# A change to a kernel

A Trainium2 kernel in raw Bass. Each change is traced through the code before it is run; then its result is given, and at the end why.

## The inputs

From the reference program:

~~~python
D_MODEL = 1024
BATCH = 1
SEQ = 512
DEPTH = 2
N_MIXERS = 2
PLE_DIM = 256
CONV_DIM = D_MODEL
CONV_WIDTH = 31
HEAD_DIM = 64
HEADS_PER_GROUP = 8
DILATION_GROUPS = ((128, 1), (512, 4), (2048, 16))
N_GROUPS = len(DILATION_GROUPS)
QKV_DIM = N_GROUPS * HEADS_PER_GROUP * HEAD_DIM
ATTN_OUT_DIM = HEADS_PER_GROUP * HEAD_DIM
BLOCK = 128
ROPE_THETA = 500000.0
ROT_DIM = HEAD_DIM // 4
EPS = 1e-6
NEG_INF = -1e30
N_CONV_LAYERS = (DEPTH + 1) // 2
N_ATTN_LAYERS = DEPTH // 2
OUT_SCALE = (2.0 * DEPTH) ** -0.5
PLE_SCALE = 0.5
DEPTH_2 = 1
CHUNK = 64
ATT_HEADS = 8
ATT_KV_HEADS = 2
ATT_HEAD_DIM = 64
IDX_HEADS = 8
IDX_HEAD_DIM = 64
TOPK_MAX = 256
Q_BLOCK = 128
MLSTM_HEADS = 4
MLSTM_QK_DIM = 64
MLSTM_V_DIM = 128
CONV_WIDTH_2 = 4
MIX_A = ATT_HEADS * ATT_HEAD_DIM
MIX_B = MLSTM_HEADS * MLSTM_V_DIM
D_FF = 2816
D_IN = sum(SPLIT_WIDTHS)
_drawn_inputs = setup_inputs
def setup_inputs(seed=0):
    out = dict(first_inputs(seed))
    for name, value in second_inputs(seed + 1).items():
        if name != "x":
            out[name + "_2"] = value
    return out
def setup_inputs(seed=0):
    import zlib
    import numpy as np
    out = dict(_drawn_inputs(seed))
    spreads = {}
    factors = {'norm_g': 7.191,
     'conv_dw_b': 5.406,
     'conv_ln_g': 8.0,
     'conv_ln_b': 8.0,
     'attn_q_norm': 8.0,
     'attn_k_norm': 8.0,
     'ple_norm_g': 33.731,
     'ffn1_norm_2': 5.276,
     'mix_norm_2': 3.849,
     'q_norm_2': 94.389,
     'k_norm_2': 92.637,
     'idx_k_norm_2': 112.232,
     'conv_b_2': 28.871,
     'b_i_2': 200.0,
     'b_f_2': 39.472,
     'm_head_norm_2': 64.0,
     'ffn2_norm_2': 23.702}
    for name, (base, spread) in spreads.items():
        noise = np.random.default_rng([zlib.crc32(name.encode()), seed]).standard_normal(out[name].shape)
        drawn = base * np.exp(spread * noise) if base else spread * noise
        out[name] = __import__('jax').numpy.asarray(drawn.astype(out[name].dtype))
    for name, factor in factors.items():
        out[name] = (out[name] * factor).astype(out[name].dtype)
    return out
~~~

## The kernel

This version passes the check below. Parts that the changes do not touch are left out, as marked.

~~~python
from collections import defaultdict
from contextlib import ExitStack, contextmanager
import numpy as np
import concourse.bass as bass
from concourse import mybir
P = 128
S = 512
D = 1024
KC = D // P
RING = 4
AHEAD = 2
EPS = 1e-6
NEG = -1e30
TAKEN = -3e38
CONV_W = 31
D_FF = 2816
FF = D_FF // P
HEAD = 64
GROUPS = 3
# ... lines 20 to 26 left out
ACT = mybir.ActivationFunctionType
AX = mybir.AxisListType
PARAMS = {}
# ... lines 30 to 42 stand in the diff
TILES0 = [sum(TILES[:n]) for n in range(15)]
READ0 = [4 + sum(READS[:n]) for n in range(15)]
LAST = 14
# ... lines 46 to 54 left out
class Counts:
    def __init__(self):
        self.n, self.rate, self.i = defaultdict(int), {}, None
    def at(self, sem, off=0):
        v = self.n.get(sem, 0) + off
        if self.i is not None and self.rate.get(sem, 0):
            if v <= 0 and not isinstance(sem, str):
                raise ValueError(f"a wait in a loop against {v}: {sem.name}")
            return self.i * self.rate[sem] + v
        return v
    def up(self, sem, by=1):
        self.n[sem] = self.n.get(sem, 0) + by
        return self.at(sem)
    @contextmanager
    def repeat(self, eng, times, rates):
        before = dict(self.n)
        self.rate = rates
        with eng.Fori(0, times) as i:
            self.i = i
            yield i
        self.i = None
        made = {s: v - before.get(s, 0) for s, v in self.n.items() if v != before.get(s, 0)}
        if made != {s: r for s, r in rates.items() if r}:
            raise ValueError("rates: " + str({(s if isinstance(s, str) else s.name): r for s, r in made.items()}))
        for s, r in made.items():
            self.n[s] = before.get(s, 0) + r * times
# ... lines 81 to 87 stand in the diff
HEAD_SUMS = {2: ("c", 0), 3: ("c", 2), 4: ("h", 0), 5: ("c", 3), 6: ("c", 4), 7: ("h", 1), 8: ("c", 5),
             10: ("h", 2), 13: ("h", 3)}
# ... lines 90 to 94 left out
FILL_NO = {u: n for n, u in enumerate(FILL)}
SIGMOIDS_AT = 9
TIMES = {"chunk": 4 * len(QK_TILES), "unit": 4 * UNITS}
def build(nc, weights, x_in, ple_in, pos_in, params_in, consts_in, masks_in, out, spill):
    ctx = ExitStack()
    with ctx:
        def sb(name, shape, dt=F32):
            return ctx.enter_context(nc.sbuf_tensor(name, shape, dt))
        def sem(name):
            return ctx.enter_context(nc.semaphore(name))
# ... lines 105 to 116 left out
        rs = sb("rs", [P, S])
        rx = sb("rx", [P, S])
        ps = ctx.enter_context(nc.psum_tensor("ps", [P, 8, S], F32))
        def const(name, n=P):
            return con[:, CONSTS[name]:CONSTS[name] + n]
        def col(name, j=0, n=1):
            return par[:, PARAMS[name] + j:PARAMS[name] + j + n]
        ident = const("ident")
        ones = const("ones")
        head_ones = const("head_ones")
        def scope(*specs):
            with ExitStack() as s:
                return [s.enter_context(nc.sbuf_tensor(n, sh, dt)) for n, sh, dt in specs]
        with ExitStack() as s_first:
            ex, at_C, at_S = [s_first.enter_context(nc.sbuf_tensor(n, [P, S], F32)) for n in ("ex", "at_C", "at_S")]
            G_hi, G_lo, pl_P1 = scope(("G_hi", [P, KC, S], F32R), ("G_lo", [P, KC, S], F32R),
                                      ("pl_P1", [P, KC, S], F32))
            with ExitStack() as s_conv:
                cv_Y, cv_G, pl_raw, pl_hi, pl_lo = [s_conv.enter_context(nc.sbuf_tensor(n, [P, m, S], dt)) for n, m, dt in (
                    ("cv_Y", KC, F32), ("cv_G", KC, F32), ("pl_raw", 4, F32), ("pl_hi", 4, F32R), ("pl_lo", 4, F32R))]
                cv_sg, cv_a, cv_yh, cv_yl, cv_acc = scope(
                    ("cv_sg", [P, 2, S], F32), ("cv_a", [P, 2, S], F32), ("cv_yh", [P, 2, PAD + S], F32R),
                    ("cv_yl", [P, 2, PAD + S], F32R), ("cv_acc", [P, 2, S], F32))
# ... lines 140 to 148 stand in the diff
        mid_hi, mid_lo = scope(("mid_hi", [P, FF, S], F32R), ("mid_lo", [P, FF, S], F32R))
        m_hi, m_lo = scope(("m_hi", [P, KC, S], F32R), ("m_lo", [P, KC, S], F32R))
        with ExitStack() as s_mix:
            def keep(n, sh, dt):
                return s_mix.enter_context(nc.sbuf_tensor(n, sh, dt))
            yb_hi, yb_lo = keep("yb_hi", [P, 4, S], F32R), keep("yb_lo", [P, 4, S], F32R)
            IW = keep("IW", [P, NQ, 8], F32)
# ... lines 156 to 160 left out
            with ExitStack() as s_ml:
                ml_U, ml_k, ml_m, ml_h, ml_EB, ml_cT = [s_ml.enter_context(nc.sbuf_tensor(n, sh, F32)) for n, sh in (
# ... lines 163 to 178 left out
        read_out = sem("read_out")
# ... lines 180 to 191 left out
        var_done = sem("var_done")
# ... lines 193 to 196 left out
        rs_done = sem("rs_done")
        tmp_done = sem("tmp_done")
        split_hi = sem("split_hi")
        split_lo = sem("split_lo")
# ... lines 201 to 208 stand in the diff
        e_done = sem("e_done")
        p_done = sem("p_done")
        t_done = sem("t_done")
        pt_done = sem("pt_done")
        o_done = sem("o_done")
        v_turned = sem("v_turned")
        v_copied = sem("v_copied")
# ... lines 216 to 218 left out
        angles_used = sem("angles_used")
# ... lines 220 to 237 left out
        def begin(k, stage):
            k.n[tile_done], k.n[read_out] = TILES0[stage], READ0[stage]
        def stage_end(eng, own, k, stage):
            for s, v in k.n.items():
                if v and s not in (tile_done, read_out, "prep", "tile") and s not in landed:
                    if followed.setdefault((stage, s), v) != v:
                        raise ValueError(f"stage {stage}, {own}: {s.name} {v}, others {followed[stage, s]}")
            if stage not in BARRIERS:
                return
            eng.drain().then_inc(ended[own], 1)
            k.up(ended[own])
# ... lines 249 to 254 stand in the diff
            return ds_U[:, m - 2, :], "q_norm2"
        def mix_out(s_):
# ... lines 257 to 280 left out
        def attention_over(k, chunk=(), unit=()):
            for kind, sems in (("chunk", chunk), ("unit", unit)):
# ... lines 283 to 286 left out
        def chunk(t, j):
            return t[:, bass.ds(j, 1), :]
        def flat(ap):
            return ap.rearrange("p a b -> p (a b)")
# ... lines 291 to 308 left out
            sp.wait_ge(stored, 16 * KC)
        @block.gpsimd
# ... lines 311 to 328 stand in the diff
            k = Counts()
            k.up(x_summed)
            def link(instr):
                instr.then_inc(act_chain, 1)
                act.wait_ge(act_chain, k.up(act_chain))
            def copy(out_ap, in_ap):
                return act.activation(out_ap, in_ap, ACT.Copy)
            def prep():
# ... lines 337 to 341 left out
                copy(w_hi[:, s, :], w_raw[:, s, :]).then_inc(hi_done, 1)
# ... lines 343 to 353 left out
            def guess(bank, scale, made=None, times=1):
                made = x_totalled if made is None else made
                act.wait_ge(made, k.up(made, times))
                if k.n.get(r0_done, 0):
                    act.wait_ge(rs_done, k.at(r0_done))
                link(act.activation(r0[:, :], ps[:, bank, :], ACT.Ln, bias=col("eps"), scale=scale))
                act.activation(r0[:, :], r0[:, :], ACT.Exp, scale=-0.5).then_inc(r0_done, 1)
                k.up(r0_done)
            def guess_var():
                act.wait_ge(var_done, k.up(var_done))
                link(act.activation(r0[:, :], var[:, :], ACT.Ln))
                act.activation(r0[:, :], r0[:, :], ACT.Exp, scale=-0.5).then_inc(r0_done, 1)
                k.up(r0_done)
            def square_x(m, n=1):
                act.wait_ge(x_summed, k.at(x_summed))
                if k.n.get(r0_done, 0):
                    act.wait_ge(rs_done, k.at(r0_done))
# ... lines 371 to 374 left out
            def new_x(m, n, hi, gain, made):
                act.wait_ge(made, k.up(made))
                square_x(m, n)
                if hi is not None:
                    for j in range(m, m + n):
                        act.activation(hi[:, j, :], X[:, j, :], ACT.Copy, scale=col(gain, j)).then_inc(split_hi, 1)
                        k.up(split_hi)
            def split(dst, src_slot=None, src=None):
                act.wait_ge(tmp_done, k.up(tmp_done))
                copy(dst, tmp[:, src_slot, :] if src is None else src).then_inc(split_hi, 1)
# ... lines 385 to 450 left out
            for c in range(KC):
# ... lines 452 to 458 left out
                copy(cv_yh[:, c % 2, PAD:PAD + S], cv_a[:, c % 2, :]).then_inc(y_hi, 1)
# ... lines 460 to 471 left out
            def projected(t):
                act.wait_ge(tile_done, k.up(tile_done))
                for q in range(2):
# ... lines 475 to 477 left out
                    copy(dst, src).then_inc(read_out, 1)
# ... lines 479 to 487 left out
            for c in range(KC):
                act.wait_ge(n_done, k.up(n_done))
# ... lines 490 to 511 left out
            def angles(u):
                if u == 6:
                    act.wait_ge(angles_done, 2)
                    act.activation(at_S[:, :], at_C[:, :], ACT.Sin).then_inc(angles_used, 1)
                    act.wait_ge(angles_used, 1)
                    act.activation(at_C[:, :], rp[:, 4, :], ACT.Sin).then_inc(angles_used, 1)
# ... lines 518 to 520 left out
            ple(H_hi, "norm_g1")
            stage_end(act, "act", k, 3)
            begin(k, 4)
# ... lines 524 to 529 stand in the diff
                    if c < 4:
                        prep()
# ... lines 532 to 545 stand in the diff
                    if v is not None:
                        pair = c if j else a
                        act.wait_ge(v_turned, GROUPS * pair + v + 1)
                        copy(at_V[:, 3 * (pair % 2) + v, :], ps[:, 1, :]).then_inc(v_copied, 1)
                    if c < 4 and j - 1 in SUM_SLOT:
# ... lines 551 to 554 left out
                    if c < 4:
                        k.up(tile_done)
                        k.up(read_out)
                        if j == 9:
                            act.wait_ge(read_out, k.at(read_out))
                            act.activation(at_SG[:, c % 2, :], at_SG[:, c % 2, :], ACT.Silu).then_inc(gated, 1)
                            k.up(gated)
                            logs()
                        elif j % 3 == 2:
                            pass
                        else:
                            act.wait_ge(tile_done, k.at(tile_done))
# ... lines 567 to 572 stand in the diff
            stage_end(act, "act", k, 4)
            begin(k, 5)
            act.dma_start(pl_P1[:, :, :], spill).then_inc(restored, 16)
# ... lines 576 to 591 left out
            for t in range(13):
                if t == 2:
                    act.wait_ge(small_turned, 1)
                    act.activation(IW[:, :, :], ps[:, 4, :].rearrange("p (b r) -> p b r", r=P)[:, :, 0:8],
                                   ACT.Copy, scale=(HEAD ** -0.5) * (8 ** -0.5)).then_inc(small_copied, 1)
# ... lines 597 to 600 left out
                    act.activation(ml_m[:, 0, :], ml_m[:, 0, :], ACT.Ln, bias=1.0).then_inc(logs_done, 1)
# ... lines 602 to 604 left out
                if 0 <= t - 4 < MH:
# ... lines 606 to 608 left out
                    copy(ml_k[:, h, :], ps[0:HEAD, 7, :]).then_inc(qk_copied, 1)
# ... lines 610 to 612 left out
                if t == 10:
                    act.wait_ge(small_turned, 2)
                    copy(ml_cT[:, :, :], ps[:, 4, 0:16].rearrange("p (b h) -> p b h", h=4)).then_inc(small_copied, 1)
                if t == 12:
                    act.wait_ge(v_turned, V0 + 1)
                    copy(ml_U[:, 4, :], ps[:, 5, :]).then_inc(v_copied, 1)
# ... lines 619 to 622 left out
                copy(first_out(t), ps[:, bank_of(k.n["prep"] - AHEAD - 1), :]).then_inc(read_out, 1)
# ... lines 624 to 627 left out
                if t >= 10:
                    n = P * (t - 8)
                    for h in range(8):
                        act.wait_ge(pe_out, k.up(pe_out))
                        if h >= 2 or t > 10:
                            act.wait_ge(dve_out, k.up(dve_out))
# ... lines 634 to 637 left out
            for s_ in range(15):
                h, phase = divmod(s_, 3)
                if s_ < 3:
                    act.wait_ge(v_turned, V0 + s_ + 2)
                    copy(ml_U[:, 5 + s_, :], ps[:, 5 if s_ == 0 else 7, :]).then_inc(v_copied, 1)
# ... lines 643 to 645 left out
                if phase == 1 and h < MH:
# ... lines 647 to 651 left out
                    for b in range(NQ):
                        at = key_block(b)
                        last = act.activation(ml_E[:, at.start:at.start + P], ml_NMd[:, b, :], ACT.Exp,
                                              bias=ml_cT[:, b, h:h + 1])
                        if b < NQ - 1:
                            last = act.activation(ml_E[:, at.start + P:at.stop], ml_NM[:, P * (b + 1):S], ACT.Exp,
                                                  bias=ml_cT[:, b, h:h + 1])
# ... lines 659 to 683 left out
            def exps(u):
                n = P * (units[u][2] + 1)
                act.wait_ge(m_done, k.up(m_done))
                act.activation(ds_P[:, u % 2, 0:n], ds_P[:, u % 2, 0:n], ACT.Exp, bias=ds_st[:, u, 1:2],
                               accum_out=ds_st[:, u, 2:3]).then_inc(e_done, 1)
# ... lines 689 to 749 left out
        def _(dve):
            k = Counts()
            k.up(x_summed)
            def link(instr):
                instr.then_inc(dve_chain, 1)
                dve.wait_ge(dve_chain, k.up(dve_chain))
# ... lines 756 to 886 left out
            for c in range(KC):
# ... lines 888 to 891 left out
                for n, t in enumerate(DVE_TAPS[c]):
                    w = col("taps", 32 * c + CONV_W - 1 - t)
                    acc = cv_acc[:, n % 2, t:S]
                    if n == 0:
                        instr = dve.tensor_scalar(acc, a, w, col("taps", 32 * c + CONV_W), ALU.mult, ALU.add)
                    elif n == 1:
                        instr = dve.tensor_scalar(acc, a[:, 0:S - t], w, None, ALU.mult)
                    else:
                        dve.wait_ge(dve_chain, k.at(dve_chain, -1))
                        instr = dve.scalar_tensor_tensor(acc, a[:, 0:S - t], w, acc, ALU.mult, ALU.add)
                    instr.then_inc(dve_chain, 1)
# ... lines 903 to 914 left out
                dve.tensor_tensor(cv_Y[:, c, :], cv_acc[:, 0, :], ps[:, 5, :], ALU.add).then_inc(y_done, 1)
# ... lines 916 to 920 left out
            for c in range(KC):
                dve.scalar_tensor_tensor(cv_Y[:, c, :], ps[:, 6, :], -1.0 / D, cv_Y[:, c, :], ALU.mult, ALU.add)\
                    .then_inc(n_done, 1)
# ... lines 924 to 943 left out
            def angles(u):
# ... lines 945 to 949 left out
                if u in (2, 4):
                    dst, turn = ((at_C[:, :], 0.0), (rp[:, 4, :], 0.25))[u == 4]
# ... lines 952 to 955 left out
                if u in (3, 5):
                    dst, shift = ((at_C[:, :], 0.0), (rp[:, 4, :], float(np.pi / 2)))[u == 5]
                    link(dve.tensor_scalar(dst, dst, shift, None, ALU.add))
                    for turn_part in TURN[1:]:
                        link(dve.scalar_tensor_tensor(dst, n, -turn_part, dst, ALU.mult, ALU.add))
# ... lines 961 to 963 left out
            begin(k, 3)
            ple(pl_P0, H_hi, H_lo, "norm_g1")
# ... lines 966 to 974 stand in the diff
                dve.wait_ge(o_done, UNITS * (a + 1))
                dve.wait_ge(gated, silus + a + 1)
                dve.tensor_tensor(tmp[:, 0, :].rearrange("p (l r) -> p r l", r=4),
                                  ps[:, 6, :].rearrange("p (r l) -> p r l", r=4),
                                  at_SG[:, a % 2, :].rearrange("p (l r) -> p r l", r=4), ALU.mult)\
                    .then_inc(tmp_done, 1)
                k.up(tmp_done)
                split(at_Yl[:, a, :], tmp[:, 0, :], at_Yh[:, a, :])
            silus = k.n[gated]
            k.up(gated, 4)
            for c in range(5):
                a = c - 1
# ... lines 987 to 1006 stand in the diff
                        prep()
                        if c == 0 and j == 0:
# ... lines 1009 to 1014 left out
                        if j == 9:
                            dve.tensor_tensor(at_SG[:, c % 2, :], ps[:, 0, :], rx[:, :], ALU.mult).then_inc(read_out, 1)
                        elif j % 3 == 2:
                            dve.tensor_tensor(at_vT, ps[:, 0, :], rx[:, :], ALU.mult).then_inc(read_out, 1)
# ... lines 1019 to 1027 stand in the diff
            attention_over(k, unit=(s_done, m_done, e_done, p_done, t_done, o_done))
            stage_end(dve, "dve", k, 4)
            begin(k, 5)
# ... lines 1031 to 1066 left out
            def index_scores(b):
                acc = allowed(b)
                for h in range(8):
                    dve.wait_ge(act_out, k.up(act_out))
                    if h == 0:
                        instr = dve.tensor_scalar(acc, ds_P[:, 0, 0:P * (b + 1)], IW[:, b, 0:1], None, ALU.mult)
                    else:
                        instr = dve.scalar_tensor_tensor(acc, ds_P[:, h % 2, 0:P * (b + 1)], IW[:, b, h:h + 1], acc,
                                                         ALU.mult, ALU.add)
                    instr.then_inc(dve_out, 1)
                    dve.wait_ge(dve_out, k.up(dve_out))
                link(dve.tensor_tensor(acc[:, b * P:(b + 1) * P], acc[:, b * P:(b + 1) * P], const("diag_block"), ALU.add))
            for t in range(13):
                prep()
                dve.wait_ge(read_out, k.up(read_out))
                if t == 0:
# ... lines 1083 to 1086 left out
                    dve.tensor_scalar(ml_g[:, 1, :], ml_g[:, 1, :], par[0:4, PARAMS["b_f"]:PARAMS["b_f"] + 1],
                                      None, ALU.add).then_inc(gates_in, 1)
                if 1 <= t <= MH:
# ... lines 1090 to 1092 left out
                    link(dve.tensor_scalar(ml_h[:, :], ml_U[:, h, :], col("conv2", 4 * h + 3), col("conv2_b", h),
                                           ALU.mult, ALU.add))
                    for tap in (1, 2, 3):
                        instr = dve.scalar_tensor_tensor(ml_h[:, tap:S], ml_U[:, h, 0:S - tap],
# ... lines 1097 to 1113 left out
                    dve.scalar_tensor_tensor(ds_kvi[:, 1, :], ds_kvi[:, 1, :], col("idx_norm"), rs[:, :], ALU.mult,
                                             ALU.mult).then_inc(n_done, 1)
# ... lines 1116 to 1121 left out
            for s_ in range(15):
# ... lines 1123 to 1130 left out
                if phase == 1 and h < MH:
                    dve.wait_ge(max_copied, h + 1)
                    for b in range(NQ):
                        instr = dve.tensor_tensor(ml_NMd[:, b, :], ml_NM[:, b * P:(b + 1) * P],
# ... lines 1135 to 1155 left out
                        link(dve.scalar_tensor_tensor(tmp[:, 0, :], ml_h[:, :], col("m_head", m), rs[:, :],
                                                      ALU.mult, ALU.mult))
# ... lines 1158 to 1242 left out
        def _(pe):
            k = Counts()
            k.up(x_summed)
            def tile(groups, arriving=None, room=None):
                s = k.n.get("tile", 0) % RING
                k.up("tile")
                pe.wait_ge(lo_done, k.up(lo_done))
                for bank, first, last, blocks in groups:
                    if room is not None and bank in room:
                        pe.wait_ge(read_out, room[bank])
                    for n, (b, x_hi, x_lo) in enumerate(blocks):
                        if arriving is not None:
                            pe.wait_ge(split_lo, arriving[n])
                        wh = w_hi[:, s, b * P:(b + 1) * P]
                        wl = w_lo[:, s, b * P:(b + 1) * P]
                        for q, (w, x) in enumerate(((wh, x_hi), (wh, x_lo), (wl, x_hi))):
                            mm = pe.matmul(ps[:, bank, :], w, x, start=first and n == 0 and q == 0,
                                           stop=last and n == len(blocks) - 1 and q == 2)
                mm.then_inc(tile_done, 1)
# ... lines 1262 to 1269 left out
            def pair(hi, lo, arriving=None):
# ... lines 1271 to 1302 left out
            def up():
                for u in range(2):
                    pe.wait_ge(read_out, k.at(read_out, -1))
                    tile([(bank_of(k.n["tile"]), True, True, blocks(H_hi, H_lo))], None if u else arrivals())
                    if u == 0:
                        norm()
                    tile([(bank_of(k.n["tile"]), True, True, blocks(H_hi, H_lo))])
                    k.up(read_out)
                with k.repeat(pe, FF // 2 - 1, {"tile": 4, lo_done: 4, read_out: 2}):
                    for u in range(2):
                        pair(H_hi, H_lo)
                k.up(split_lo, FF)
            begin(k, 0)
            pe.wait_ge(con_loaded, 16)
            for q in range(4):
                pe.wait_ge(sq_done, k.up(sq_done))
                for j in range(2):
                    mm = pe.matmul(ps[:, 7, :], ones, (sq, tmp)[q % 2][:, j, :], start=q + j == 0, stop=q + j == 4)
                mm.then_inc(sq_used, 1)
# ... lines 1322 to 1348 left out
            pe.wait_ge(dve_out, k.up(dve_out))
# ... lines 1350 to 1357 left out
            pe.matmul(ps[:, 6, :], ones, cv_Y[:, KC - 1, :], start=False, stop=True,
                      skip_group_check=True).then_inc(pe_out, 1)
# ... lines 1360 to 1368 left out
            pe.wait_ge(rs_done, k.at(rs_done))
# ... lines 1370 to 1376 left out
            k.up(split_lo, KC)
# ... lines 1378 to 1380 left out
            stage_end(pe, "pe", k, 3)
            begin(k, 4)
# ... lines 1383 to 1389 stand in the diff
                    if c < 4:
                        first = c == 0 and j == 0
                        pe.wait_ge(read_out, k.at(read_out, -1 if first else 0))
                        tile([(0, True, True, blocks(H_hi, H_lo))], arrivals() if first else None)
                        k.up(read_out)
                        if first:
# ... lines 1396 to 1453 stand in the diff
            attention_over(k, unit=(s_done, m_done, p_done, t_done, pt_done, o_done), chunk=(r0_done, rs_done, n_done))
            k.up(split_lo, 4)
            stage_end(pe, "pe", k, 4)
            begin(k, 5)
            for m in range(4):
                pe.wait_ge(read_out, k.at(read_out, -1))
                tile([(2 * (m % 2) + n, True, True, blocks(at_Yh, at_Yl, n=4, first=4 * n)) for n in range(2)])
# ... lines 1461 to 1475 left out
            def turn_values(h, bank):
                pe.wait_ge(read_out, k.at(read_out, -1))
                if h:
                    pe.wait_ge(v_copied, V0 + h)
                for b in range(NQ):
                    mm = pe.transpose(ps[:, bank, b * P:(b + 1) * P], ml_U[:, 4 + h, b * P:(b + 1) * P], ident)
                mm.then_inc(v_turned, 1)
            norm()
            k.up(split_lo, KC)
            for t in range(13):
                single(H_hi, H_lo, None if t else arrivals(), READ0[9] - 3 + bank_of(k.n["tile"]) if t < 4 else 0)
                if t == 1:
                    pe.wait_ge(read_out, k.at(read_out, -1))
                    for b in range(NQ):
                        mm = pe.transpose(ps[:, 4, b * P:(b + 1) * P], ml_sm[:, b * P:(b + 1) * P], ident)
                    mm.then_inc(small_turned, 1)
# ... lines 1492 to 1506 left out
                if t == 9:
                    pe.wait_ge(rs_done, k.at(rs_done))
                    pe.wait_ge(gates_done, 1)
                    for b in range(NQ):
                        mm = pe.transpose(ps[:, 4, 4 * b:4 * b + 4], ml_g[:, 0, b * P:(b + 1) * P], ident[0:4, 0:4])
                    mm.then_inc(small_turned, 1)
                if t >= 11:
                    turn_values(t - 11, 5)
                if t >= 10:
                    b = t - 9
                    if t == 10:
                        pe.wait_ge(read_out, k.at(read_out, -1))
                        pe.wait_ge(n_done, k.up(n_done))
                        pe.wait_ge(qk_copied, MH)
                    for h in range(8):
                        if h >= 2 or b > 1:
                            pe.wait_ge(act_out, k.up(act_out))
                        rows = slice(HEAD * (h % 2), HEAD * (h % 2) + HEAD)
                        pe.matmul(ps[:, 6 + h % 2, 0:P * (b + 1)], ds_U[rows, 4 + h // 2, b * P:(b + 1) * P],
                                  ds_kvi[rows, 1, 0:P * (b + 1)], start=True, stop=True).then_inc(pe_out, 1)
# ... lines 1527 to 1529 left out
            for s_ in range(15):
# ... lines 1531 to 1537 left out
                if phase == 0 and h < MH:
# ... lines 1539 to 1543 left out
                    for n in range(2):
                        mm = pe.matmul(ps[:, 5 - n, :],
# ... lines 1546 to 1548 left out
                if phase == 1 and h < MH:
                    pe.wait_ge(max_copied, h + 1)
                    pe.wait_ge(qk_copied, MH)
                    for b in range(NQ):
                        mm = pe.matmul(flat(ps[:, 4:7, :])[:, key_block(b)], ml_k[:, h, b * P:(b + 1) * P],
                                       ml_U[0:HEAD, h, b * P:S], start=True, stop=True)
                    mm.then_inc(kq_made, 1)
                if phase == 2 and h < MH:
                    if h:
                        pe.wait_ge(h_done, h)
                    for b in range(NQ):
                        pe.wait_ge(kq_done, NQ * h + b + 1)
                        for bank, w in ((2, ml_U[:, 4 + h, b * P:(b + 1) * P]), (3, ones)):
                            mm = pe.matmul(ps[:, bank, P * b:S], w, ml_E[:, key_block(b)], start=b == 0,
                                           stop=b == NQ - 1, skip_group_check=True)
                    mm.then_inc(sums_made, 1)
                if s_ == 9:
                    pe.wait_ge(rs_done, k.at(rs_done))
                    pe.wait_ge(read_out, k.at(read_out, -1))
                    for b in range(NQ):
                        mm = pe.transpose(ps[:, 7, b * P:(b + 1) * P], ds_kvi[:, 2, b * P:(b + 1) * P], ident)
# ... lines 1570 to 1681 left out
def _arrays(x, p, positions, norm_g, conv_w_in, conv_dw, conv_dw_b, conv_ln_g, conv_ln_b, conv_w_out, attn_w_in,
# ... lines 1683 to 1688 left out
    at = [0]
# ... lines 1690 to 1694 left out
        return np.stack([_tiles(a), _tiles(b)], axis=1).reshape(-1, P, a.shape[0])
# ... lines 1696 to 1720 left out
    put(np.stack([t[n] for c in range(4) for n in [s + 4 * g + c for g in range(3) for s in (0, 12, 24)] + [36 + c]]))
# ... lines 1722 to 1726 left out
        w, np.cumsum([512, 128, 128, 512, 64, 8, 512, 512, 4, 4, 512, D]), axis=1)
# ... lines 1728 to 1744 left out
    def param(name, v):
        params[:v.shape[0], PARAMS[name]:PARAMS[name] + v.shape[1]] = v
    param("norm_g0", _cols(norm_g[0]))
    param("norm_g1", _cols(norm_g[1]))
    param("ple_g0", _cols(ple_norm_g[0]))
    param("ple_g1", _cols(ple_norm_g[1]))
    taps = np.concatenate([conv_dw[0], conv_dw_b[0][None]])
    param("taps", taps.reshape(32, KC, P).transpose(2, 1, 0).reshape(P, -1))
    param("ln_g", _cols(conv_ln_g[0]))
    param("ln_b", _cols(conv_ln_b[0]))
# ... lines 1755 to 1760 stand in the diff
    param("conv2_b", _cols(conv_b_2[0]))
    param("m_head", _cols(m_head_norm_2[0]))
    param("ffn2", _cols(ffn2_norm_2[0]))
    param("b_i", b_i_2[0][:, None])
    param("b_f", b_f_2[0][:, None])
    inv = (1.0 / (f(500000.0) ** (np.arange(0, 16, 2, dtype=f) / f(16)))).astype(f)
    freq = np.zeros(HEAD, f)
    freq[0:16] = np.tile(inv, 2)
    param("inv_freq", np.tile(freq, 2)[:, None])
    param("eps", np.full((P, 1), EPS, f))
# ... lines 1771 to 1783 stand in the diff
    res = np.arange(4)[None, :, None]
    key = np.arange(S)[None, None, :]
    dist = 4 * lq + res - key
    near = (dist >= 0) & (dist <= 128)
    lk = np.arange(P)[None, None, :]
    same = np.broadcast_to(lq >= lk, (P, 4, P))
    masks = np.where(np.concatenate([near, same, same & ((lq - lk) % 4 == 0)], axis=2), f(0), f(NEG)).astype(f)
# ... lines 1791 to 1797 left out
~~~

## The check

Each version is built for the chip and then run in the instruction-level simulator with its race detector on. The run must end, and the outputs must be finite and agree with the reference within bounds. A version can fail by a data race, a semaphore race, a deadlock, NaN or inf, wrong values, a read of memory that it has not written, or a refusal by the build. The simulator fills memory that was never written with NaN and refuses most reads of bytes that still belong to an earlier tile.

## Change 1, to the kernel above

~~~diff
--- before.py
+++ after.py
@@ -30,13 +30,13 @@
 _at = 0
 for _name, _n in (("norm_g0", 8), ("norm_g1", 8), ("ple_g0", 8), ("ple_g1", 8), ("taps", 8 * 32), ("ln_g", 8),
                   ("ln_b", 8), ("q_norm", 1), ("k_norm", 1), ("ffn1", 8), ("mix", 8), ("q_norm2", 1),
-                  ("k_norm2", 1), ("idx_norm", 1), ("conv2", 4 * 4), ("conv2_b", 4), ("m_head", 4), ("ffn2", 8),
+                  ("k_norm2", 1), ("idx_norm", 1), ("q_pair", 1), ("k_pair", 1), ("turn", 1), ("conv2", 4 * 4), ("conv2_b", 4), ("m_head", 4), ("ffn2", 8),
                   ("b_i", 1), ("b_f", 1), ("inv_freq", 1), ("eps", 1), ("w_mq", 4 * 64), ("w_mk", 4 * 64)):
     PARAMS[_name] = _at
     _at += _n
 NPARAM = _at
-CONSTS = {"ident": 0, "ones": 128, "head_ones": 256, "rot": 384, "diag_block": 512, "diag_causal": 640}
-NCONST = 768
+CONSTS = {"ident": 0, "ones": 128, "head_ones": 256, "diag_block": 384, "diag_causal": 512}
+NCONST = 640
 N_TILES = 32 + 4 + 8 + 8 + 40 + 4 + 8 + (2 * FF + 24) + 40 + 8 + 8 + (2 * FF + 24)
 READS = (8, 8, 8, 8, 40, 4, 8, FF, 8, 28, 16, 4, 8, FF, 8)
 TILES = (32, 4, 8, 8, 40, 4, 8, 2 * FF, 24, 28, 16, 4, 8, 2 * FF, 24)
@@ -81,7 +81,6 @@
 SLOTS = 10
 QK_TILES = (0, 1, 3, 4, 6, 7)
 SUM_SLOT = {t + 1: n for n, t in enumerate(QK_TILES)}
-ROT_SLOT = {t + 2: n for n, t in enumerate(QK_TILES)}
 V_SLOT = {3 * g + 3: g for g in range(GROUPS)}
 UNITS = 8
 IDX_TILE = 5
@@ -140,9 +139,9 @@
                 pl_P0, pl_half = scope(("pl_P0", [P, KC, S], F32), ("pl_half", [P, 4, S], F32))
             _, _, _, rp = scope(("rp_Y", [P, KC, S], F32), ("rp_G", [P, KC, S], F32), ("rp_raw", [P, 4, S], F32),
                                 ("rp", [P, 5, S], F32))
-            (at_raw, at_ab, at_mask, at_G, at_SG, at_Sm, at_PT, at_st, at_Yh, at_Yl, at_V) = scope(
-                ("at_raw", [P, 12, S], F32), ("at_ab", [P, 2, S], F32), ("at_mask", [P, 4, 768], F32),
-                ("at_G", [P, 4, P], F32), ("at_SG", [P, 2, S], F32),
+            (at_raw, at_pair, at_mask, at_T, at_SG, at_Sm, at_PT, at_st, at_Yh, at_Yl, at_V) = scope(
+                ("at_raw", [P, 12, S], F32), ("at_pair", [P, 2, S], F32), ("at_mask", [P, 4, 768], F32),
+                ("at_T", [P, 2, S], F32), ("at_SG", [P, 2, S], F32),
                 ("at_Sm", [P, 768], F32), ("at_PT", [P, 768], F32), ("at_st", [P, 4, 4], F32),
                 ("at_Yh", [P, 4, S], F32R), ("at_Yl", [P, 4, S], F32R), ("at_V", [P, 6, S], F32))
             at_vT = tmp[:, 1, :]
@@ -201,8 +200,7 @@
         act_out = sem("act_out")
         dve_out = sem("dve_out")
         pe_out = sem("pe_out")
-        pool_out = sem("pool_out")
-        rot_done = sem("rot_done")
+        pair_loaded = [sem(f"pair_loaded{i}") for i in range(2)]
         n_done = sem("n_done")
         s_done = sem("s_done")
         m_done = sem("m_done")
@@ -249,6 +247,10 @@
             for other in ended:
                 if other != own:
                     eng.wait_ge(ended[other], k.up(ended[other]))
+        def unit_home(a, u):
+            if a == 3 and u % 2:
+                return 0, at_raw[:, 0:2, :].rearrange("p a s -> p (a s)")[:, 0:768]
+            return 2, at_Sm[:, :]
         def dsa_chunk(m):
             if m < 2:
                 return ds_kvi[:, m, :], ("k_norm2", "idx_norm")[m]
@@ -311,18 +313,6 @@
         def _(pool):
             k = Counts()
             for stage in BARRIERS:
-                if stage == 4:
-                    begin(k, 4)
-                    pool.wait_ge(angles_used, 2)
-                    for n in range(TIMES["chunk"]):
-                        c, m = divmod(n, len(QK_TILES))
-                        pool.wait_ge(read_out, k.at(read_out, 10 * c + QK_TILES[m] + 1))
-                        if n:
-                            pool.wait_ge(rot_done, n)
-                        for which, table in enumerate((at_C, at_S)):
-                            instr = pool.tensor_tensor(at_ab[:, which, :], at_raw[:, 6 * (c % 2) + m, :], table[:, :],
-                                                       ALU.mult)
-                        instr.then_inc(pool_out, 1)
                 stage_end(pool, "pool", k, stage)
         @block.scalar
         def _(act):
@@ -524,6 +514,7 @@
             act.wait_ge(spilled, 32)
             act.dma_start(at_mask[:, :, :], masks_in).then_inc(mask_loaded, 16)
             k.up(dve_out)
+            normed = k.n[n_done]
             for c in range(5):
                 a = c - 1
                 for j in range(SLOTS):
@@ -532,14 +523,17 @@
                         if c == 0 and j == 0:
                             logs()
                             guess(4, 1.0 / D)
-                    if a >= 0 and 0 <= j - 2 < UNITS:
-                        act.wait_ge(t_done, UNITS * a + j - 1)
-                        copy(at_PT[:, :], flat(ps[:, 4:6, :])[:, 0:768]).then_inc(pt_done, 1)
-                    if a >= 0 and 0 <= j - 1 < UNITS:
-                        act.wait_ge(m_done, UNITS * a + j)
-                        st = at_st[:, (j - 1) % 4, :]
-                        act.activation(at_Sm[:, :], at_Sm[:, :], ACT.Exp, bias=st[:, 1:2], accum_out=st[:, 2:3])\
-                            .then_inc(e_done, 1)
+                    for step in ((1, 2) if c == 4 else (2, 1)):
+                        if a < 0 or not 0 <= j - step < UNITS:
+                            continue
+                        if step == 2:
+                            act.wait_ge(t_done, UNITS * a + j - 1)
+                            copy(at_PT[:, :], flat(ps[:, 4:6, :])[:, 0:768]).then_inc(pt_done, 1)
+                        else:
+                            act.wait_ge(m_done, UNITS * a + j)
+                            st, probs = at_st[:, (j - 1) % 4, :], unit_home(a, j - 1)[1]
+                            act.activation(probs, probs, ACT.Exp, bias=st[:, 1:2], accum_out=st[:, 2:3])\
+                                .then_inc(e_done, 1)
                     v = V_SLOT.get(j - 1) if c < 4 else None
                     if j == 0 and a >= 0:
                         v = GROUPS - 1
@@ -567,6 +561,15 @@
                             raw = at_raw[:, 6 * (c % 2) + QK_TILES.index(j), :]
                             copy(raw, ps[:, 0, :]).then_inc(read_out, 1)
                             act.wait_ge(read_out, k.at(read_out))
+                            n = len(QK_TILES) * c + QK_TILES.index(j)
+                            if n == 0:
+                                act.wait_ge(dve_out, k.at(dve_out))
+                            if n >= 2:
+                                act.wait_ge(n_done, normed + n - 1)
+                            for h in range(2):
+                                for to, of in ((0, 8), (8, 0)):
+                                    act.dma_start(at_pair[h * HEAD + to:h * HEAD + to + 8, n % 2, :],
+                                                  raw[h * HEAD + of:h * HEAD + of + 8, :])                                        .then_inc(pair_loaded[n % 2], 16)
                             square(raw)
             split(at_Yh[:, 3, :], 0)
             attention_over(k, unit=(m_done, e_done, t_done, pt_done, o_done), chunk=(n_done,))
@@ -966,9 +969,14 @@
             stage_end(dve, "dve", k, 3)
             begin(k, 4)
             dve.wait_ge(spilled, 32)
-            for j, gain in enumerate(("q_norm", "k_norm")):
-                dve.tensor_scalar(at_G[:, 2 * j, :], ident, col(gain), None, ALU.mult)
-                dve.tensor_scalar(at_G[:, 2 * j + 1, :], const("rot"), col(gain), None, ALU.mult)
+            dve.wait_ge(angles_used, 2)
+            dve.memset(at_pair[:, :, :], 0.0)
+            for j in range(2):
+                link(dve.tensor_tensor(at_st[:, 0, j:j + 1], col(("q_pair", "k_pair")[j]), col("turn"), ALU.mult))
+            dve.tensor_scalar(at_T[:, 0, :], at_C[:, :], col("k_norm"), None, ALU.mult)
+            dve.tensor_scalar(at_T[:, 1, :], at_S[:, :], at_st[:, 0, 1:2], None, ALU.mult)
+            link(dve.tensor_scalar(at_C[:, :], at_C[:, :], col("q_norm"), None, ALU.mult))
+            link(dve.tensor_scalar(at_S[:, :], at_S[:, :], at_st[:, 0, 0:1], None, ALU.mult))
             dve.drain().then_inc(dve_out, 1)
             k.up(dve_out)
             def gate(a):
@@ -987,20 +995,15 @@
                 for j in range(SLOTS):
                     if c < 4 and j - 1 in SUM_SLOT:
                         head_var(1)
-                    if j == 0 and a >= 0 or c < 4 and j - 1 in ROT_SLOT:
-                        pair, n = (c, ROT_SLOT[j - 1]) if j else (a, len(QK_TILES) - 1)
-                        dve.wait_ge(rot_done, len(QK_TILES) * pair + n + 1)
-                        dve.tensor_tensor(at_raw[:, 6 * (pair % 2) + n, :], ps[:, 7, :], rs[:, :], ALU.mult)\
-                            .then_inc(n_done, 1)
-                        dve.wait_ge(n_done, k.up(n_done))
                     if a >= 0 and 0 <= j - 1 < UNITS:
                         u = j - 1
                         st = at_st[:, u % 4, :]
                         if u == 0 and a == 0:
                             dve.wait_ge(mask_loaded, 16)
                         dve.wait_ge(s_done, UNITS * a + u + 1)
+                        bank, probs = unit_home(a, u)
                         link(dve.tensor_tensor_reduce(
-                            out=at_Sm[:, :], in0=flat(ps[:, 2:4, :])[:, 0:768], in1=at_mask[:, u % 4, :],
+                            out=probs, in0=flat(ps[:, bank:bank + 2, :])[:, 0:768], in1=at_mask[:, u % 4, :],
                             scale=HEAD ** -0.5, scalar=TAKEN, op0=ALU.add, op1=ALU.max, accum_out=st[:, 0:1]))
                         dve.tensor_scalar(st[:, 1:2], st[:, 0:1], -1.0, None, ALU.mult).then_inc(m_done, 1)
                     if c < 4:
@@ -1019,9 +1022,18 @@
                     if a >= 0 and 0 <= j - 1 < UNITS:
                         dve.wait_ge(e_done, UNITS * a + u + 1)
                         link(dve.reciprocal(st[:, 3:4], st[:, 2:3]))
-                        dve.tensor_scalar(at_Sm[:, :], at_Sm[:, :], st[:, 3:4], None, ALU.mult).then_inc(p_done, 1)
+                        dve.tensor_scalar(probs, probs, st[:, 3:4], None, ALU.mult).then_inc(p_done, 1)
                     if c < 4 and j - 1 in SUM_SLOT:
                         head_newton()
+                        n = SUM_SLOT[j - 1]
+                        raw, pair = at_raw[:, 6 * (c % 2) + n, :], at_pair[:, n % 2, :]
+                        even, odd = ((at_C[:, :], at_S[:, :]), (at_T[:, 0, :], at_T[:, 1, :]))[n % 2]
+                        dve.wait_ge(pair_loaded[n % 2], 64 * (3 * c + n // 2 + 1))
+                        dve.tensor_tensor(pair, pair, odd, ALU.mult)
+                        link(dve.tensor_tensor(raw, raw, even, ALU.mult))
+                        link(dve.tensor_tensor(raw, raw, pair, ALU.add))
+                        dve.tensor_tensor(raw, raw, rs[:, :], ALU.mult).then_inc(n_done, 1)
+                        dve.wait_ge(n_done, k.up(n_done))
                     if j == 0 and a >= 1:
                         gate(a - 1)
             gate(3)
@@ -1383,7 +1395,51 @@
             k.up(dve_out)
             k.up(r0_done)
             k.up(rs_done)
-            normed, sums, gated_out = k.n[n_done], k.n[rs_done], k.n[split_lo]
+            normed, gated_out = k.n[n_done], k.n[split_lo]
+            def unit_scores(a, j):
+                if a < 0 or j >= UNITS:
+                    return
+                rows, r = slice(HEAD * (j // 4), HEAD * (j // 4) + HEAD), j % 4
+                if j == 0:
+                    pe.wait_ge(n_done, normed + len(QK_TILES) * (a + 1))
+                elif a < 3:
+                    pe.wait_ge(m_done, UNITS * a + j)
+                elif j == 1:
+                    pe.wait_ge(read_out, k.at(read_out))
+                    pe.wait_ge(v_copied, GROUPS * 4)
+                    pe.wait_ge(var_done, 4 * len(QK_TILES))
+                else:
+                    pe.wait_ge(m_done, UNITS * a + j - 1)
+                bank = unit_home(a, j)[0]
+                q = 6 * (a % 2)
+                pe.matmul(ps[:, bank, :], at_raw[rows, q, r:S:4], at_raw[rows, q + 1, :], start=True, stop=True)
+                for g in (1, 2):
+                    mm = pe.matmul(ps[:, bank + 1, (g - 1) * P:g * P], at_raw[rows, q + 2 * g, r:S:4],
+                                   at_raw[rows, q + 2 * g + 1, r:S:4], start=True, stop=True)
+                mm.then_inc(s_done, 1)
+            def unit_values(a, j):
+                if 0 <= j - 2 < UNITS:
+                    u = j - 2
+                    rows, r = slice(HEAD * (u // 4), HEAD * (u // 4) + HEAD), u % 4
+                    if u == 0:
+                        pe.wait_ge(v_copied, GROUPS * (a + 1))
+                        if a:
+                            pe.wait_ge(split_lo, gated_out + a)
+                    pe.wait_ge(pt_done, UNITS * a + u + 1)
+                    for b in (4, 5, 0, 1, 2, 3):
+                        g, v = (0, b) if b < 4 else (b - 3, r)
+                        q0, q1 = (0, P) if b >= 4 else (32 * b, min(32 * b + 64, P))
+                        mm = pe.matmul(ps[rows, 6, r * P + q0:r * P + q1],
+                                       at_V[:, 3 * (a % 2) + g, v * P + rows.start:v * P + rows.stop],
+                                       at_PT[:, b * P + q0:b * P + q1], start=b == 4, stop=b == 3,
+                                       skip_group_check=True)
+                    mm.then_inc(o_done, 1)
+                if 0 <= j - 1 < UNITS:
+                    pe.wait_ge(p_done, UNITS * a + j)
+                    for b in range(6):
+                        mm = pe.transpose(ps[:, 4 + b // 4, (b % 4) * P:(b % 4 + 1) * P],
+                                          at_Sm[:, b * P:(b + 1) * P], ident)
+                    mm.then_inc(t_done, 1)
             for c in range(5):
                 a = c - 1
                 for j in range(SLOTS):
@@ -1396,58 +1452,23 @@
                             pe.wait_ge(x_summed, k.at(x_summed))
                             pe.matmul(ps[:, 4, :], ones, var[:, :], start=True, stop=True).then_inc(x_totalled, 1)
                             k.up(x_totalled)
-                            pe.wait_ge(dve_out, k.at(dve_out))
-                    if c < 4 and j in ROT_SLOT:
-                        n = len(QK_TILES) * c + ROT_SLOT[j]
-                        pe.wait_ge(pool_out, n + 1)
-                        if n:
-                            pe.wait_ge(n_done, normed + n)
-                        for which in range(2):
-                            mm = pe.matmul(ps[:, 7, :], at_G[:, 2 * (n % 2) + which, :], at_ab[:, which, :],
-                                           start=which == 0, stop=which == 1)
-                        mm.then_inc(rot_done, 1)
-                    if a >= 0 and 0 <= j - 2 < UNITS:
-                        u = j - 2
-                        rows, r = slice(HEAD * (u // 4), HEAD * (u // 4) + HEAD), u % 4
-                        if u == 0:
-                            pe.wait_ge(v_copied, GROUPS * (a + 1))
-                            if a:
-                                pe.wait_ge(split_lo, gated_out + a)
-                        pe.wait_ge(pt_done, UNITS * a + u + 1)
-                        for b in range(6):
-                            g, v = (0, b) if b < 4 else (b - 3, r)
-                            mm = pe.matmul(ps[rows, 6, r * P:(r + 1) * P],
-                                           at_V[:, 3 * (a % 2) + g, v * P + rows.start:v * P + rows.stop],
-                                           at_PT[:, b * P:(b + 1) * P], start=b == 0, stop=b == 5)
-                        mm.then_inc(o_done, 1)
-                    if a >= 0 and 0 <= j - 1 < UNITS:
-                        pe.wait_ge(p_done, UNITS * a + j)
-                        for b in range(6):
-                            mm = pe.transpose(ps[:, 4 + b // 4, (b % 4) * P:(b % 4 + 1) * P],
-                                              at_Sm[:, b * P:(b + 1) * P], ident)
-                        mm.then_inc(t_done, 1)
-                    if a >= 0 and j < UNITS:
-                        rows, r = slice(HEAD * (j // 4), HEAD * (j // 4) + HEAD), j % 4
-                        if j == 0:
-                            pe.wait_ge(n_done, normed + len(QK_TILES) * (a + 1))
-                        elif UNITS * a + j:
-                            pe.wait_ge(m_done, UNITS * a + j)
-                        q = 6 * (a % 2)
-                        pe.matmul(ps[:, 2, :], at_raw[rows, q, r:S:4], at_raw[rows, q + 1, :], start=True, stop=True)
-                        for g in (1, 2):
-                            mm = pe.matmul(ps[:, 3, (g - 1) * P:g * P], at_raw[rows, q + 2 * g, r:S:4],
-                                           at_raw[rows, q + 2 * g + 1, r:S:4], start=True, stop=True)
-                        mm.then_inc(s_done, 1)
+                    if c == 4:
+                        unit_scores(a, j)
+                    if a >= 0:
+                        unit_values(a, j)
+                    if 0 <= a < 3:
+                        unit_scores(a, j)
                     if c < 4 and j in V_SLOT:
                         g = V_SLOT[j]
-                        pe.wait_ge(rs_done, sums + len(QK_TILES) * c + 2 * g + 2)
+                        pe.wait_ge(var_done, len(QK_TILES) * c + 2 * g + 2)
                         for b in range(NQ):
                             v = at_vT[:, b * P:(b + 1) * P] if g == 0 else at_vT[:, b:S:4]
                             mm = pe.transpose(ps[:, 1, b * P:(b + 1) * P], v, ident)
                         mm.then_inc(v_turned, 1)
                     if c < 4 and j in SUM_SLOT:
                         n = len(QK_TILES) * c + SUM_SLOT[j]
-                        pe.wait_ge(rs_done, sums + n)
+                        if n:
+                            pe.wait_ge(var_done, n)
                         if n > 1:
                             pe.wait_ge(v_copied, n // 2)
                         sum_squares(0, 1, 1, head_ones)
@@ -1755,6 +1776,10 @@
     for name, v in (("q_norm", attn_q_norm), ("k_norm", attn_k_norm), ("q_norm2", q_norm_2), ("k_norm2", k_norm_2),
                     ("idx_norm", idx_k_norm_2)):
         param(name, np.concatenate([v[0], v[0]])[:, None])
+    swap = np.array([64 * h + (d ^ 8 if d < 16 else d) for h in range(2) for d in range(HEAD)])
+    for name, v in (("q_pair", attn_q_norm), ("k_pair", attn_k_norm)):
+        param(name, np.concatenate([v[0], v[0]])[swap][:, None])
+    param("turn", np.tile(np.repeat(np.array([-1.0, 1.0, 0.0], f), (8, 8, 48)), 2)[:, None])
     param("ffn1", _cols(ffn1_norm_2[0]))
     param("mix", _cols(mix_norm_2[0]))
     param("conv2", conv_w_2[0].reshape(4, 4, P).transpose(2, 1, 0).reshape(P, 16))
@@ -1771,13 +1796,8 @@
     param("w_mq", w_mq_2[0].transpose(1, 0, 2).reshape(P, -1))
     param("w_mk", w_mk_2[0].transpose(1, 0, 2).reshape(P, -1))
     r, c = np.arange(P)[:, None], np.arange(P)[None, :]
-    rot = np.zeros((P, P), f)
-    for h in (0, HEAD):
-        for d in range(8):
-            rot[h + d + 8, h + d] = -1.0
-            rot[h + d, h + d + 8] = 1.0
     consts = np.concatenate(
-        [np.eye(P, dtype=f), np.ones((P, P), f), (r // HEAD == c // HEAD).astype(f), rot,
+        [np.eye(P, dtype=f), np.ones((P, P), f), (r // HEAD == c // HEAD).astype(f),
          np.where((r < 64) & (c >= 64), f(NEG), f(0)), np.where(c < r, f(NEG), f(0))],
         axis=1).astype(f)
     lq = np.arange(P)[:, None, None]
~~~

### Trace

1. Hunks in order.
- PARAMS gains q_pair, k_pair and turn (3 columns). CONSTS loses rot, so NCONST goes from 768 to 640. ROT_SLOT goes.
- at_ab becomes at_pair (same size), and at_G [P,4,P] becomes at_T [P,2,S].
- pool_out and rot_done go; pair_loaded[0..1] come. unit_home(a,u) gives a PSUM bank and a probability buffer.
- The Pool engine loses its loop.
- ACT gains `normed`, swaps the order of its two unit steps for c == 4, takes exp in unit_home, and issues four DMAs per q/k tile.
- DVE scales the tables, memsets at_pair, applies the rotation itself, and uses unit_home.
- PE splits its work into unit_scores and unit_values. The value matmuls are narrowed, and rs_done waits become var_done waits.
- _arrays drops rot and adds three params.

2. Constants. The concatenation is eye, ones, head_ones, diag_block, diag_causal, which is 5*128 = 640 and matches the offsets 0, 128, 256, 384, 512. rot was used only by the removed at_G lines among those printed.

3. Space, counted in 2048-byte tiles from the s_first base. ex, at_C and at_S take 3. Then at_raw 12, at_pair 2, at_mask 6, at_T 2, at_SG 2, at_Sm 1.5, at_PT 1.5, at_st 64 bytes, at_Yh 4, at_Yl 4, at_V 6 give 41 tiles + 64 bytes. The sum is 44 tiles + 64 bytes. mid_hi and mid_lo, from the same base, take 2*22 = 44 tiles and fitted before. con shrinks by 512 bytes and par grows by 12, so the new peak lies more than 400 bytes below what mid already needed. It fits.

4. Does at_T meet live data? It covers tiles 20 and 21 of the inner base, where rp[:,0:2] lies. DVE waits `spilled, 32` and `angles_used, 2`, and rp[:,4] (tile 24) was read by ACT before that count. The rp work on DVE comes earlier in its own queue and is waited for through `link`.

5. Rotation arithmetic. The old result for d < 8 was -g[d+8]*x[d+8]*sin. The new at_pair row d holds raw row d+8, and the odd table holds sin*g[swap(d)]*turn with turn -1. For d = 8..15 turn is +1 with row d-8. Rows 16 and up stay 0 from the memset. `freq` is tiled twice over 16, so sin agrees at d and d+8. Even n are q tiles and take at_C and at_S; odd n are k tiles and take at_T. The two gains and their swapped forms match.

6. DMA counts. Each tile makes 4*16 = 64 on pair_loaded[n % 2]. For c=0, slots 0, 2, 4 wait 64, 128, 192; for c=3, slot 5 waits 64*(9+2+1) = 768, which is 12 tiles. Reissue for n waits `normed + n - 1`, so tile n-2 has been consumed and two groups never share a count. n=0 waits dve_out, after the memset and drain. DVE overwrites raw only after pair_loaded, so the DMAs' reads are over; square(raw) feeds the sum that head_var consumes first.

7. Can ACT's new wait stall? ACT in slot t waits for DVE's rotation of a tile three slots back, done in DVE slot t-1. That slot needs ACT work of slot t-1 at most. For n=6 (c=1, slot 0) tile 4 ends in slot 8 of c=0. No cycle appears.

8. DVE's unlinked multiply of pair is followed by a linked multiply of raw. DVE is a strict FIFO and the later completion is waited for before pair is read.

9. PE bank 1 now waits var_done. Sum n waits n, V of group g waits 6c+2g+2, and head_var is in DVE slot 3g+3. The at_vT data is covered by the same slot's tile wait on read_out. Whether var_done starts at 0 in stage 4 depends on lines left out.

10. Value matmuls. Block b holds keys 128b..128b+127. With distance 0..128 the queries run from 128b to 128b+255, so l runs from 32b to 32b+63. The range (32b, min(32b+64,128)) covers that. Blocks 4 and 5 come first at full width, with start on b == 4, so each column is initialised.

11. unit_home for a == 3. Even units use banks 2 and 3 and at_Sm; odd units use banks 0 and 1 and at_raw[:, 0:2]. Scores of a=3 read q = 6 upwards, so slots 0 and 1 are free. j=1 waits read_out, v_copied 12 and var_done 24, which empties banks 0 and 1. j=2 waits m_done 25, so unit 0 has left bank 2. The banks hold up.

12. Who reads the probabilities of odd units? DVE's reduce writes `out=probs`, ACT's exp works on probs, and DVE's scale works on probs. The transpose in unit_values, though, is `pe.transpose(..., at_Sm[:, b * P:(b + 1) * P], ident)`, with no unit_home. For a=3, u=1 the data is in at_raw[:, 0:2], while PE reads at_Sm, where unit 0's probabilities remain. The value is already wrong.

13. Is that read also ordered against writes of at_Sm? For c == 4, PE slot 2 runs unit_scores(3,2) first (waits m_done 25, raises s_done to 27). Then come the values of unit 0, then the transposes of unit 1, after p_done 26. DVE slot 2 raises p_done to 26 and goes on to slot 3. There `dve.wait_ge(s_done, 27)` was met before the transposes, and the reduce writes unit_home(3,2), which is at_Sm. Slot 3 of c=4 has no tile, prep, head_var or gate before it. So DVE's write and PE's read of at_Sm both start from p_done 26 with nothing between them. The same recurs for u=3 against unit 4 and for u=5 against unit 6.

14. Would the even units be safe? Unit 0's transposes are in PE slot 1, before scores of unit 2 in slot 2, and PE matmuls complete in program order, so s_done 27 covers them. Only the odd transposes, which read the wrong buffer, lack an order.

15. ACT for c == 4: exp of u=j-1 precedes the PT copy of u=j-2. The copy waits t_done, raised after the values of the unit before, so at_PT is free. Banks 4 and 5 are rewritten only after pt_done. No stall follows.

16. Weighing. The stale at_Sm operand gives wrong values in half of the last chunk's units, but they show only at the comparison. The unordered read and write of at_Sm around p_done 26 is present on every schedule and is met while running. Nothing certain comes earlier. The forecast is a data race on at_Sm.

Verdict before the run: it fails with a data race (chance of passing: 3 in 100).

### Result

The version failed with a data race.

~~~text
RaceCondition: Single-core race (core 0)
WRITE(at_Sm) without proper synchronization with prior op READ(at_Sm) which is PE instruction #2688, but this WRITE is only synchronized with PE instructions through #2681.
Prior Instruction I-8857 :  PE Matmult wait:S[p_done]>=26 out=[dt.float32@ps_set+2048:[[4096, 128], [1, 128]]] in=[dt.float32@con_set:[[640, 128], [1, 128]], dt.float32@at_Sm_set:[[768, 128], [1, 128]]] start_tensor_calc=True stop_tensor_calc=True is_transpose=True tile_size=(128, 128) tile_position=(0, 0) 
Current Instruction I-4063 : DVE TENSOR_TENSOR_REDUCE_ADD_MAX wait:S[s_done]>=27 out=[dt.float32@at_Sm_set:[[768, 128], [1, 768]], dt.float32@at_st_set+8:[[16, 128], [1, 1]]] in=[dt.float32@ps_set+1024:[[4096, 128], [1, 768]], dt.float32@at_mask_set+1536:[[3072, 128], [1, 768]], -300000000000000000000000000000000000000, 0.125] isa_opcode=174 verify=True op_name=TENSOR_TENSOR_REDUCE_ADD_MAX rd1_en=True subdim=0 shape=CustomDveShape.TTSS imm2=0.0 row=1 perf_max=0 stateful=False 
~~~

## Trying a fix

Steps 12 and 13 found it: PE #2688, waiting on `p_done` 26, transposes `at_Sm` for unit 1, while DVE I-4063, waiting on `s_done` 27, writes it for unit 2. The change gave odd units another buffer; the transpose must read it too.

~~~diff
--- before.py
+++ after.py
@@ -1439,5 +1439,5 @@
                     for b in range(6):
                         mm = pe.transpose(ps[:, 4 + b // 4, (b % 4) * P:(b % 4 + 1) * P],
-                                          at_Sm[:, b * P:(b + 1) * P], ident)
+                                          unit_home(a, j - 1)[1][:, b * P:(b + 1) * P], ident)
                     mm.then_inc(t_done, 1)
             for c in range(5):
~~~

Each transpose then reads its unit's own buffer, right in value. Scores of unit u+2 follow the transposes of unit u in PE's queue, so `s_done` orders the next write to either buffer. No count or space changes. Banks 0 and 1 were emptied before unit 1, and bank reuse waits for `m_done` two units back. What remains is a hidden fault in the rotation, in the narrowed value matmuls or in left-out lines; that weighs little. Chance of passing: 88 in 100.

The patched version passed the check.

The run confirms that the race on `at_Sm` is gone and that the outputs agree with the reference; it settles nothing about a chip. The patch cures the fault and adds no wait. The cause's "gave odd units another buffer" holds only under `if a == 3 and u % 2`. The forecast's doubt about the rotation, the narrowed matmuls and left-out lines did not come true in this check.

## Why change 1 failed

Rule, from the message and the code: a semaphore orders a write only after the PE work issued before its increment. Before the change, each slot transposed unit j-1 and then raised s_done for unit j, so one `at_Sm` was enough. With scores moved ahead for `c == 4`, that order is gone and one `at_Sm` without a further wait is not enough; here two homes alternate. On a chip the unpatched kernel would transpose the wrong buffer for the odd units of the last chunk, `a == 3`, whatever the timing, and would race as well.

The trace in hindsight. Steps 12 and 13 decided it: the missed `at_Sm` operand, and s_done 27 raised ahead of the transposes that wait for p_done 26.

Step 7 holds. DVE rotates a tile under `j - 1 in SUM_SLOT`, so tile 0, awaited in slot 3, is rotated in slot 2, and tile 4 in slot 8.

Step 9 holds on the slot of `head_var`: its slots are 2, 3, 5, 6, 8 and 9, so the last one for group g is 3g+3. It left open the start value of var_done, which rests on left-out lines. The patched version keeps those waits and passes.

Step 14 holds, and with the patch its argument covers the odd units too: unit 1's transposes are in PE slot 2, before the scores of unit 3 in slot 3, so s_done 28 covers them.

To carry over. When a buffer gains a second home chosen by a helper, check that every engine's writer and reader takes the helper's address. When a producer step moves ahead of a consumer step on PE, recheck which reads its semaphore increment still covers.
